# A change to a kernel

A Trainium2 kernel in Tile. Each change is traced through the code before it is run; then its result is given, and at the end why.

## The inputs

From the reference program:

~~~python
D_MODEL = 1024
BATCH = 1
SEQ = 256
DEPTH = 1
D_MIX = D_MODEL
ATT_HEADS = 8
ATT_KV_HEADS = 2
ATT_HEAD_DIM = D_MIX // 16
ATT_WIDTH = ATT_HEADS * ATT_HEAD_DIM
ATT_KV_WIDTH = ATT_KV_HEADS * ATT_HEAD_DIM
WINDOW = 128
MLSTM_HEADS = 4
MLSTM_WIDTH = D_MIX - ATT_WIDTH
MLSTM_HEAD_DIM = MLSTM_WIDTH // MLSTM_HEADS
MLSTM_CHUNK = 64
QK_CONV_WIDTH = 4
IN_COLS = ATT_WIDTH + 2 * ATT_KV_WIDTH + 4 * MLSTM_WIDTH + 2 * MLSTM_HEADS
X_HEADS = 4
X_HEAD_DIM = D_MODEL // X_HEADS
MEM_LEN = 256
D_FF = 2816
FFN_CONV_WIDTH = 3
RMS_EPS = 1e-6
NEG_BIG = -1e30
DEPTH_2 = 2
CHUNK = 64
N_A = max(1, DEPTH_2 // 2)
N_B = DEPTH_2 - N_A
GDN_HEADS = 8
GDN_HEAD_DIM = 128
GDN_WIDTH = GDN_HEADS * GDN_HEAD_DIM
CONV_WIDTH = 4
SB_HEADS = 16
SB_HEAD_DIM = 64
SB_WIDTH = SB_HEADS * SB_HEAD_DIM
Q_BLOCK = 128
EPS = 1e-6
_drawn_inputs = setup_inputs
def setup_inputs(seed=0):
    out = dict(first_inputs(seed))
    for name, value in second_inputs(seed + 1).items():
        if name != "x":
            out[name + "_2"] = value
    return out
def setup_inputs(seed=0):
    import zlib
    import numpy as np
    out = dict(_drawn_inputs(seed))
    spreads = {}
    factors = {'norm_mix_g': 6.434,
     'conv_qk_b': 8.0,
     'attn_sinks': 4.001,
     'norm_xattn_g': 8.0,
     'norm_mem_g': 8.0,
     'norm_ffn_g': 3.789,
     'conv_ffn_b': 5.439,
     'norm_final_g': 2.83,
     'norm_g_2': 8.0,
     'b_ada_2': 2.899,
     'a_log_a_2': 3.215,
     'o_gain_a_2': 8.0,
     'kv_norm_g_2': 8.0,
     'b_ada_kv_2': 8.0,
     'k_gain_2': 8.0,
     'q_gain_b_2': 8.0}
    for name, (base, spread) in spreads.items():
        noise = np.random.default_rng([zlib.crc32(name.encode()), seed]).standard_normal(out[name].shape)
        drawn = base * np.exp(spread * noise) if base else spread * noise
        out[name] = jnp.asarray(drawn.astype(out[name].dtype))
    for name, factor in factors.items():
        out[name] = (out[name] * factor).astype(out[name].dtype)
    return out
~~~

## The kernel

This version passes the check below. Parts that the changes do not touch are left out, as marked.

~~~python
import math
from contextlib import ExitStack
import numpy as np
import concourse.bass as bass
import concourse.tile as tile
from concourse import mybir
from concourse._compat import with_exitstack
F32 = mybir.dt.float32
F32R = mybir.dt.float32r
BF16 = mybir.dt.bfloat16
AF = mybir.ActivationFunctionType
ALU = mybir.AluOpType
AX = mybir.AxisListType
PSUM = bass.MemoryType.PSUM
P = 128
T = 256
D = 1024
KT = 8
# ... lines 19 to 28 left out
def _layout(inp):
# ... lines 30 to 35 left out
    w_main = np.concatenate([w_in[:, :512][:, perm], w_in[:, 512:2816]], axis=1)
    a["w_in"] = _chunks(w_main)
    a["wg_m"] = np.ascontiguousarray(w_in[:, 2816:2824].reshape(KT, P, 8).transpose(1, 0, 2))
    w_out = i["w_out"][0]
    a["w_out"] = _chunks(np.concatenate([w_out[:512][perm], w_out[512:]], axis=0))
    a["wq"] = _chunks(i["wq_x"][0])
    a["wkv"] = _chunks(i["wkv_x"][0])
    a["wo"] = _chunks(i["wo_x"][0])
    up = i["w_up"][0]
    up = np.stack([up[:, :DFF].reshape(D, 22, P), up[:, DFF:].reshape(D, 22, P)], axis=2)
    a["w_up"] = _chunks(np.ascontiguousarray(up.reshape(D, 2 * DFF)))
    a["w_down"] = np.ascontiguousarray(
# ... lines 48 to 54 stand in the diff
    a["w_in_a"] = _chunks(np.ascontiguousarray(w_a[:, :4096]))
    a["wg_a"] = np.ascontiguousarray(w_a[:, 4096:].reshape(KT, P, 16).transpose(1, 0, 2))
    a["w_out_a"] = _chunks(i["w_out_a_2"][0])
    a["w_kv"] = _chunks(i["w_kv_2"])
    a["w_in_b"] = _chunks(i["w_in_b_2"][0])
    a["w_out_b"] = _chunks(i["w_out_b_2"][0])
    vec = []
    pos = 0
    def put(name, arr):
        nonlocal pos
        vec.append(np.asarray(arr, np.float32))
# ... lines 66 to 91 left out
    put("a_log", np.tile(i["a_log_a_2"][0][None], (P, 1)))
# ... lines 93 to 102 left out
    def tput(name, arr):
        nonlocal pos2
        tab.append(np.asarray(arr, np.float32).reshape(P, -1))
        n = tab[-1].shape[1]
        _VEC[name] = (pos2, pos2 + n)
        pos2 += n
    tput("ident", np.eye(P))
    tput("ones", np.ones((P, P)))
    tput("bones", (r // 64 == c // 64))
    own = np.where(r >= c, r - c, 1e32)
    prev = np.where(c > r, r + P - c, 1e32)
    tput("dist", np.concatenate([own, prev, own], axis=1))
    tput("le", np.concatenate([(r <= c), np.ones((P, P))], axis=1))
    tput("gt", (r > c))
    tput("nge", -1.0 * (r >= c))
    tput("nones", -np.ones((P, P)))
# ... lines 119 to 126 stand in the diff
    tput("ohc", ohc)
    tput("mgt", np.where(r > c, NEG, 0.0))
    tput("mge", np.where(r >= c, NEG, 0.0))
    a["tab"] = np.ascontiguousarray(np.concatenate(tab, axis=1))
    return a
@with_exitstack
def body(ctx: ExitStack, tc: tile.TileContext, a, out, dbg=None):
    nc = tc.nc
    cp = ctx.enter_context(tc.tile_pool(name="cp", bufs=1))
    wp = ctx.enter_context(tc.tile_pool(name="wp", bufs=3))
    bp = ctx.enter_context(tc.tile_pool(name="bp", bufs=11))
    sp = ctx.enter_context(tc.tile_pool(name="sp", bufs=3))
    pm = ctx.enter_context(tc.tile_pool(name="pm", bufs=3, space=PSUM))
    pq = ctx.enter_context(tc.tile_pool(name="pq", bufs=5, space=PSUM))
    uid = [0]
    def nm(s):
        uid[0] += 1
        return f"{s}{uid[0]}"
    def big(dt=F32, shape=(P, KT, T)):
        return bp.tile(list(shape), dt, tag="big", name=nm("big"))
    def psm():
# ... lines 148 to 160 stand in the diff
    vec = cp.tile(list(a["vec"].shape), F32, name="vec")
    tab = cp.tile(list(a["tab"].shape), F32, name="tab")
    xT = big()
    memT = big()
# ... lines 165 to 171 stand in the diff
    def vr(name):
        s, e = _VEC[name]
        return vec[:, s:e]
    def tb(name, j=0, n=P):
        s = _VEC[name][0]
        return tab[:, s + j * n:s + (j + 1) * n]
    ident = tb("ident")
    ones = tb("ones")
    onec = ones[:, 0:1]
    mk16 = cp.tile([P, 3, P], BF16, name="mk16")
# ... lines 182 to 190 stand in the diff
        for s in (slice(0, h), slice(h, kt)):
            m = s.stop - s.start
            hi = wp.tile([P, m, n], F32R, tag="whi", name=nm("whi"), bufs=4)
            lo = wp.tile([P, m, n], F32R, tag="wlo", name=nm("wlo"), bufs=4)
            S.activation(hi, raw[:, s, :], AF.Copy)
            V.tensor_tensor(lo, raw[:, s, :], hi.bitcast(F32), op=ALU.subtract)
            out += [(hi[:, k, :], lo[:, k, :]) for k in range(m)]
        return out
    def split(src, hi, lo):
        S.activation(hi, src, AF.Copy)
        V.tensor_tensor(lo, src, hi.bitcast(F32), op=ALU.subtract)
    def proj(src, hh, n=2):
        wt = weights(src, KT, n * P)
        ps = psm()
        for k in range(KT):
            whi, wlo = wt[k]
            for m in range(n):
                ms = slice(m * P, (m + 1) * P)
                mm(ps[:, m, :], lhsT=whi[:, ms], rhs=hh[0][:, k, :],
                   start=(k == 0 and m == 0), stop=False, skip_group_check=True)
                mm(ps[:, m, :], lhsT=whi[:, ms], rhs=hh[1][:, k, :],
                   start=False, stop=False, skip_group_check=True)
                mm(ps[:, m, :], lhsT=wlo[:, ms], rhs=hh[0][:, k, :],
                   start=False, stop=(k == KT - 1), skip_group_check=True)
        return ps
    def proj_tok(src, hh):
        wt = weights(src, KT, T)
        ps = psm()
        for k in range(KT):
            whi, wlo = wt[k]
            for t in range(2):
                q = slice(t * P, (t + 1) * P)
                mm(ps[:, t, :], lhsT=hh[0][:, k, q], rhs=whi,
                   start=(k == 0 and t == 0), stop=False, skip_group_check=True)
                mm(ps[:, t, :], lhsT=hh[0][:, k, q], rhs=wlo,
                   start=False, stop=False, skip_group_check=True)
                mm(ps[:, t, :], lhsT=hh[1][:, k, q], rhs=whi,
                   start=False, stop=(k == KT - 1), skip_group_check=True)
        return ps
    def rstd(ss, n, shape=(P, T), tag=None, bufs=1):
        w = int(np.prod(shape[1:]))
        own = None if w in GEN else "rstd%d" % w
# ... lines 233 to 250 stand in the diff
        for k in range(KT):
            t = sm((P, T))
            V.tensor_scalar(t, x[:, k, :], vc(g, k), None, op0=ALU.mult)
            split(t, hi[:, k, :], lo[:, k, :])
        return hi, lo
    def bc2(ap):
# ... lines 257 to 291 stand in the diff
        ps = proj(a["wkv"][c], hm)
        V.tensor_tensor(kxT[:, 2 * c:2 * c + 2, :], ps, bc2(rm), op=ALU.mult)
    ssx = sumsq(xT)
    rx = rstd(ssx, D, tag="rs", bufs=2)
    hx = (big(F32R), big(F32R))
    for k in range(KT):
        t = sm((P, T))
        V.scalar_tensor_tensor(t, xT[:, k, :], vc("g_mix", k), rx, op0=ALU.mult, op1=ALU.mult)
        split(t, hx[0][:, k, :], hx[1][:, k, :])
    m1 = big()
    aqT, akT = m1[:, 0:4, :], m1[:, 4, :]
    av = m1[:, 5, :].rearrange("p (t n) -> p t n", t=2)
    mqk = big()
    m2 = big()
    mv = m2[:, 0:4, :].rearrange("p (t c) n -> p t (c n)", t=2)
    sg = m2[:, 4:8, :]
    for c in range(2):
        ps = proj(a["w_in"][c], hx)
        S.activation(aqT[:, 2 * c:2 * c + 2, :], ps, AF.Copy)
    wt = weights(a["w_in"][2], KT, T)
    ps = psm()
    pv = psq((P, 2, P))
    for k in range(KT):
        whi, wlo = wt[k]
        for i, (w, h) in enumerate(((whi, 0), (whi, 1), (wlo, 0))):
            mm(ps[:, 0, :], lhsT=w[:, 0:P], rhs=hx[h][:, k, :],
               start=(k == 0 and i == 0), stop=(k == KT - 1 and i == 2))
        for t in range(2):
            for i, (w, h) in enumerate(((whi, 0), (wlo, 0), (whi, 1))):
                mm(pv[:, t, :], lhsT=hx[h][:, k, t * P:(t + 1) * P], rhs=w[:, P:2 * P],
                   start=(k == 0 and i == 0 and t == 0), stop=(k == KT - 1 and i == 2),
                   skip_group_check=True)
    S.activation(akT, ps[:, 0, :], AF.Copy)
    S.activation(av, pv, AF.Copy)
    gw = cp.tile([P, KT, 8], F32, name="gw")
    nc.scalar.dma_start(out=gw, in_=a["wg_m"])
# ... lines 328 to 335 stand in the diff
            S.activation(y, ps, AF.Identity, scale=vc(names + str(taps - 1), j), bias=vc(bias, j))
        for s in range(1, taps):
            V.scalar_tensor_tensor(y[:, s:], ps[:, :T - s], vc(names + str(taps - 1 - s), j),
                                   y[:, s:], op0=ALU.mult, op1=ALU.add)
        return y
    for c in range(4):
# ... lines 342 to 354 stand in the diff
            for i, (w, h) in enumerate(((gwh, 0), (gwh, 1), (gwl, 0))):
                mm(pif[:, g, :], lhsT=w[:, k, g * 4:g * 4 + 4], rhs=hx[h][:, k, :],
                   start=(k == 0 and i == 0), stop=(k == KT - 1 and i == 2))
    rows_ = big()
    gi, gf, ge, gB, gG, gm = (rows_[0:4, i, :] for i in range(6))
    gA, gn, rd = gi, gf, ge
    one4 = ones[0:4, 0:1].to_broadcast([4, T])
# ... lines 362 to 375 stand in the diff
        PE.transpose(pac[:, t, :], gA[:, t * P:(t + 1) * P], ident[0:4, 0:4])
    acol = sm((P, 2, 4), "acol")
    V.tensor_copy(acol, pac)
    cat = (big(F32R), big(F32R))
    mx = sm((P, 8, 2), "mx")
    nmx = sm((P, 8, 2), "nmx")
    es = sm((P, 8, 2), "es")
    den = sm((P, 8, 2), "den")
    tscs = [big(F32, (P, 4, 384)) for _ in range(2)]
    tsc = [tscs[h // 4][:, h % 4, :] for h in range(8)]
    for h in range(8):
        j, b = h % 4, (h // 4) * 64
        bs = slice(b, b + 64)
        pss = psq((P, 384))
        mm(pss[:, 0:P], lhsT=aqT[bs, j, 0:P], rhs=akT[bs, 0:P], start=True, stop=True)
        mm(pss[:, P:384], lhsT=aqT[bs, j, P:T], rhs=akT[bs, :], start=True, stop=True)
        V.scalar_tensor_tensor(tsc[h], tb("dist", 0, 384), -8.0 * 2.0 ** -(h + 1), pss,
                               op0=ALU.mult, op1=ALU.add)
        V.tensor_reduce(mx[:, h, 0:1], tsc[h][:, 0:P], axis=AX.X, op=ALU.max)
        V.tensor_reduce(mx[:, h, 1:2], tsc[h][:, P:384], axis=AX.X, op=ALU.max)
    sk = vr("sinks").unsqueeze(2).to_broadcast([P, 8, 2])
# ... lines 397 to 406 stand in the diff
    pos = {}
    for h in [0, 4, 1, 5, 2, 6, 3, 7]:
        j, b = h % 4, (h // 4) * 64
        bs = slice(b, b + 64)
        for n, q in ((0, slice(0, P)), (1, slice(P, 384))):
            V.tensor_scalar(tsc[h][:, q], tsc[h][:, q], den[:, h, n:n + 1], None, op0=ALU.mult)
        pt = psq((P, 384))
        for q in range(3):
            PE.transpose(pt[:, q * P:(q + 1) * P], tsc[h][:, q * P:(q + 1) * P], ident)
        pT = sm((P, 384))
        S.activation(pT, pt, AF.Copy)
        if b == 0:
            pos[j] = psq((P, T))
        po = pos[j]
        mm(po[bs, :], lhsT=av[:, 0, bs], rhs=pT[:, 0:T], start=True, stop=False)
        mm(po[bs, P:T], lhsT=av[:, 1, bs], rhs=pT[:, T:384], start=False, stop=True)
        if b:
            split(po, cat[0][:, j, :], cat[1][:, j, :])
    def onehot(h):
        o = sm((16, P), "oh", bufs=3)
        G.tensor_copy(o, ident[0:16, h:h + 1].to_broadcast([16, P]))
        return o
    pd = psq((4, T))
    for h in range(4):
        pe = psq((P, 384))
        oh = onehot(h)[0:4]
        mm(pe[:, 0:T], lhsT=oh, rhs=gn, start=True, stop=False, skip_group_check=True)
        mm(pe[:, T:384], lhsT=oh, rhs=gn[:, P:T], start=False, stop=False, skip_group_check=True)
# ... lines 435 to 442 stand in the diff
        s2 = sm((P, 384))
        V.scalar_tensor_tensor(s2, pss, 128.0 ** -0.5, W, op0=ALU.mult, op1=ALU.mult)
        pn = psq((P, T))
        hs = slice(h * P, (h + 1) * P)
        mm(pn, lhsT=mv[:, 0, hs], rhs=s2[:, 0:T], start=True, stop=False)
        mm(pn[:, P:T], lhsT=mv[:, 1, hs], rhs=s2[:, T:384], start=False, stop=True)
        oc = tb("ohc", h, 4)
        mm(pd, lhsT=oc, rhs=s2[:, 0:T], start=(h == 0), stop=False)
        mm(pd[:, P:T], lhsT=oc, rhs=s2[:, T:384], start=False, stop=(h == 3))
        V.tensor_tensor(sg[:, h, :], pn, sg[:, h, :], op=ALU.mult)
    S.activation(rd, pd, AF.Abs)
    V.tensor_tensor(rd, rd, gm, op=ALU.max)
    V.reciprocal(rd, rd)
    for h in range(4):
        pb = psq((P, T))
        mm(pb, lhsT=onehot(h)[0:4], rhs=rd, start=True, stop=True)
        t2 = sm((P, T))
        V.tensor_tensor(t2, sg[:, h, :], pb, op=ALU.mult)
        split(t2, cat[0][:, 4 + h, :], cat[1][:, 4 + h, :])
    for c in range(4):
        ps = proj_tok(a["wkv"][4 + c], hm)
        for t in range(2):
            V.tensor_scalar(vx[:, t, c * T:(c + 1) * T], ps[:, t, :], rmc[:, t:t + 1], None, op0=ALU.mult)
    def residual(src, hh, x):
        xn = big()
        for c in range(4):
            ps = proj(src[c], hh)
            V.tensor_tensor(xn[:, 2 * c:2 * c + 2, :], ps, x[:, 2 * c:2 * c + 2, :], op=ALU.add)
# ... lines 471 to 476 stand in the diff
    for c in range(4):
        ps = proj(a["wq"][c], hq)
        V.tensor_tensor(qxT[:, 2 * c:2 * c + 2, :], ps, bc2(rq), op=ALU.mult)
    cat2 = (big(F32R), big(F32R))
    for h in range(4):
        PT = sm((P, 2, T))
        for n in range(2):
            q = slice(n * P, (n + 1) * P)
            pss = psq((P, T))
            for d in range(2):
                mm(pss, lhsT=qxT[:, 2 * h + d, q], rhs=kxT[:, 2 * h + d, :], start=(d == 0), stop=(d == 1))
            m1 = sm((P, 3), "xm", bufs=3)
# ... lines 489 to 495 stand in the diff
            for m in range(2):
                PE.transpose(pt[:, m, :], p[:, m * P:(m + 1) * P], ident)
            S.activation(PT[:, :, q], pt, AF.Copy)
        for d in range(2):
            po = psq((P, T))
            cs = slice(h * 256 + d * P, h * 256 + (d + 1) * P)
            for m in range(2):
                mm(po, lhsT=vx[:, m, cs], rhs=PT[:, m, :], start=(m == 0), stop=(m == 1))
# ... lines 504 to 509 stand in the diff
    ul = [big(F32R) for _ in range(3)]
    for m in range(22):
        ps = proj(a["w_up"][m], hf)
# ... lines 513 to 519 stand in the diff
    x3 = big()
    for m in range(8):
        ps = psm()
        n = 0
        for hf_ in range(2):
            wt = weights(a["w_down"][2 * m + hf_], 11, P)
            for k in range(11):
                whi, wlo = wt[k]
                kk = hf_ * 11 + k
                for w, u in ((whi, uh), (whi, ul), (wlo, uh)):
                    mm(ps[:, 0, :], lhsT=w, rhs=u[kk // 8][:, kk % 8, :], start=(n == 0), stop=(n == 65))
# ... lines 531 to 541 stand in the diff
        V.scalar_tensor_tensor(y0[:, k, :], x3[:, k, :], vc("g_fin", k), r3, op0=ALU.mult, op1=ALU.mult)
    dump("x1", y0)
    def modulated(x, r, mg, sh):
        hi, lo = big(F32R), big(F32R)
        for k in range(KT):
            t = sm((P, T))
            V.scalar_tensor_tensor(t, x[:, k, :], mg[:, k:k + 1], r, op0=ALU.mult, op1=ALU.mult)
            V.tensor_scalar(t, t, sh[:, k:k + 1], None, op0=ALU.add)
            split(t, hi[:, k, :], lo[:, k, :])
        return hi, lo
    ry = rstd(sumsq(y0), D, tag="rs", bufs=2)
    ha = modulated(y0, ry, mg0, sh0)
    gwa = cp.tile([P, KT, 16], F32, name="gwa")
    nc.scalar.dma_start(out=gwa, in_=a["wg_a"])
    gwah = cp.tile([P, KT, 16], F32R, name="gwah")
    gwal = cp.tile([P, KT, 16], F32R, name="gwal")
    split(gwa, gwah, gwal)
    pg = psq((P, 2, 16))
    for t in range(2):
        for k in range(KT):
            for i, (w, h) in enumerate(((gwah, 0), (gwal, 0), (gwah, 1))):
                mm(pg[:, t, :], lhsT=ha[h][:, k, t * P:(t + 1) * P], rhs=w[:, k, :],
                   start=(k == 0 and i == 0), stop=(k == KT - 1 and i == 2))
# ... lines 565 to 602 stand in the diff
    V.tensor_tensor(rows[:, :, 8:16], rn[:, :, 8:16], beta, op=ALU.mult)
    prow = psq((16, 2, P))
    for t in range(2):
        PE.transpose(prow[:, t, :], rows[:, t, :], ident)
    rowT = sm((16, T), "rowT")
    V.tensor_copy(rowT, prow)
    AT_ = [big(F32, (P, 4, 384)) for _ in range(2)]
# ... lines 610 to 633 stand in the diff
        pe = psq((P, 384))
        mm(pe[:, 0:T], lhsT=gt, rhs=g0[:, 0:T], start=True, stop=False, skip_group_check=True)
        mm(pe[:, P:T], lhsT=ones, rhs=g0[:, T:384], start=False, stop=False, skip_group_check=True)
        mm(pe[:, T:384], lhsT=gt, rhs=g0[:, T:384], start=False, stop=False, skip_group_check=True)
# ... lines 638 to 699 stand in the diff
        Y1 = Ys[(2 * h + 1) // GB][:, (2 * h + 1) % GB, :]
        pv = psq((P, 3, P))
        vn = sm((P, 3, P))
        mm(pv[:, 0, :], lhsT=Y0, rhs=bV[:, 0, h, :], start=True, stop=True)
        S.activation(vn[:, 0, :], pv[:, 0, :], AF.Copy)
        mm(pv[:, 1, :], lhsT=U[h][:, P:T], rhs=vn[:, 0, :], start=True, stop=True)
        V.tensor_tensor(vn[:, 1, :], bV[:, 1, h, :], pv[:, 1, :], op=ALU.subtract)
        mm(pv[:, 2, :], lhsT=Y1, rhs=vn[:, 1, :], start=True, stop=True)
        S.activation(vn[:, 2, :], pv[:, 2, :], AF.Copy)
        po = psq((P, T))
        mm(po, lhsT=vn[:, 0, :], rhs=AT[h][:, 0:T], start=True, stop=False)
        mm(po[:, P:T], lhsT=vn[:, 2, :], rhs=AT[h][:, T:384], start=False, stop=True)
        sq = sm((P, T))
        S.activation(sq, po, AF.Square)
        pr = psq((P, T))
        mm(pr, lhsT=ones, rhs=sq, start=True, stop=True)
        r = rstd(pr, 128.0)
        t1 = sm((P, T))
        V.scalar_tensor_tensor(t1, po, vc("o_gain"), r, op0=ALU.mult, op1=ALU.mult)
        V.tensor_tensor(t1, t1, zs[:, h, :], op=ALU.mult)
        split(t1, cat3[0][:, h, :], cat3[1][:, h, :])
    y1 = big()
    for c in range(4):
        ps = proj(a["w_out_a"][c], cat3)
        for m in range(2):
            k = 2 * c + m
# ... lines 726 to 747 stand in the diff
        for c in range(4):
            ps = proj(src[c], hh)
            sq = sm((P, 2, T))
            S.activation(sq, ps, AF.Square)
            pr = psq((P, 2, T))
            mm(pr, lhsT=bones, rhs=sq, start=True, stop=True)
            r = rstd(pr, 64.0, (P, 2, T))
            V.scalar_tensor_tensor(o[:, 2 * c:2 * c + 2, :], ps, vc(gain), r, op0=ALU.mult, op1=ALU.mult)
            if scale is not None:
                V.tensor_scalar(o[:, 2 * c:2 * c + 2, :], o[:, 2 * c:2 * c + 2, :], scale, None, op0=ALU.mult)
        return o
    kb_ = headnorm([a["w_kv"][c] for c in range(4)], hk, "k_gain", None)
    qb_ = headnorm([a["w_in_b"][c] for c in range(4)], hb, "q_gain", 0.125)
    vb = big(F32, (P, 2, D))
# ... lines 762 to 797 stand in the diff
        for m in range(2):
            k = 2 * c + m
            V.scalar_tensor_tensor(o[:, m, :], ps[:, m, :], gt1[:, k:k + 1], y1[:, k, :],
                                   op0=ALU.mult, op1=ALU.add)
        nc.sync.dma_start(out=out[:, 2 * c:2 * c + 2, :], in_=o)
def kernel(**inputs):
# ... lines 804 to 815 left out
~~~

## The check

Each version is built for the chip and then run in the instruction-level simulator with its race detector on. The run must end, and the outputs must be finite and agree with the reference within bounds. A version can fail by a data race, a semaphore race, a deadlock, NaN or inf, wrong values, a read of memory that it has not written, or a refusal by the build. The simulator fills memory that was never written with NaN and refuses most reads of bytes that still belong to an earlier tile. Tile gives a tile its slot at its first write; tiles of one tag take their slots in the order in which the code first writes them, while other ready work may be reordered; a deadlock over slots is found when the kernel is built.

## Change 1, to the kernel above

~~~diff
--- before.py
+++ after.py
@@ -48,7 +48,7 @@
         i["w_down"][0].reshape(2, 11, P, 8, P).transpose(3, 0, 2, 1, 4).reshape(16, P, 11, P))
     def ada(w):
         n = w.shape[1] // D
-        return w.reshape(4, 2, P, n, D).transpose(3, 0, 2, 1, 4)
+        return w.reshape(KT, P, n, D).transpose(2, 0, 1, 3)
     a["w_ada"] = np.ascontiguousarray(np.concatenate(
         [ada(i["w_ada_2"][0]), ada(i["w_ada_kv_2"]), ada(i["w_ada_2"][1])], axis=0))
     w_a = i["w_in_a_2"][0]
@@ -119,8 +119,10 @@
     lv = []
     for l in range(7):
         b = 1 << l
-        lv.append(((r // (2 * b)) == (c // (2 * b))) & ((r % (2 * b)) < b) & ((c % (2 * b)) >= b))
-    tput("lev", np.concatenate(lv, axis=1))
+        m = ((r // (2 * b)) == (c // (2 * b))) & ((r % (2 * b)) < b) & ((c % (2 * b)) >= b)
+        lv.append(m if l == 0 else m.T)
+    tput("lev0", lv[0])
+    tput("levT", np.concatenate(lv[1:], axis=1))
     ohc = np.zeros((P, 4, 4))
     for h in range(4):
         ohc[:, h, h] = 1.0
@@ -148,13 +150,30 @@
         return pm.tile([P, 2, T], F32, tag="pm", name=nm("pm"))
     def psq(shape=(P, 512)):
         return pq.tile(list(shape), F32, tag="pq", name=nm("pq"))
-    GEN = {256: ("s1", 9), 384: ("s15", 7), 512: ("s2", 5)}
+    GEN = {256: ("s1", 8), 384: ("s15", 6), 512: ("s2", 5)}
     def sm(shape, tag=None, dt=F32, bufs=1):
         if tag is None:
             tag, bufs = GEN[int(np.prod(shape[1:]))]
         return sp.tile(list(shape), dt, tag=tag, name=nm(tag), bufs=bufs)
     V, S, G, PE = nc.vector, nc.scalar, nc.gpsimd, nc.tensor
     mm = PE.matmul
+    SETS = {AF.Exp: "natural_log_exp_and_others", AF.Ln: "natural_log_exp_and_others",
+            AF.Silu: "silu_and_others", AF.Sigmoid: "sigmoid_and_others"}
+    phase = {"set": None, "load": None, "ops": []}
+    NOSYNC = mybir.DependencyInfo(mybir.DependencyClass.NoSync, mybir.DependencyReason.DATA)
+    def act(out, in_, func, **kw):
+        want = SETS.get(func)
+        if want is None:
+            return S.activation(out, in_, func, **kw)
+        if phase["set"] != want:
+            ld = S.preload_act_table_set(want)
+            for p in phase["ops"] or ([phase["load"]] if phase["load"] else []):
+                tc.add_manual_dep(ld.ins, p.ins.name, NOSYNC, reason="table order")
+            phase.update(set=want, load=ld, ops=[])
+        i = S.activation(out, in_, func, **kw)
+        tc.add_manual_dep(i.ins, phase["load"].ins.name, NOSYNC, reason="table order")
+        phase["ops"].append(i)
+        return i
     def dump(name, ap):
         if dbg is not None and name in dbg:
             nc.sync.dma_start(out=dbg[name], in_=ap)
@@ -165,7 +184,7 @@
     nc.sync.dma_start(out=memT, in_=a["memT"])
     nc.scalar.dma_start(out=vec, in_=a["vec"])
     nc.scalar.dma_start(out=tab, in_=a["tab"])
-    nc.sync.dma_start(out=xT, in_=a["xT"])
+    nc.scalar.dma_start(out=xT, in_=a["xT"])
     def vc(name, j=0):
         s = _VEC[name][0]
         return vec[:, s + j:s + j + 1]
@@ -182,9 +201,13 @@
     V.tensor_copy(mk16[:, 0, :], ident)
     V.tensor_copy(mk16[:, 1, :], tb("mgt"))
     V.tensor_copy(mk16[:, 2, :], tb("mge"))
+    tri = cp.tile([P, 2, P], F32R, name="tri")
+    V.tensor_copy(tri[:, 0, :], tb("nge"))
+    V.tensor_copy(tri[:, 1, :], tb("nones"))
+    nge, nones = tri[:, 0, :], tri[:, 1, :]
     id16, mgt16, mge16 = mk16[:, 0, :], mk16[:, 1, :], mk16[:, 2, :]
     def weights(src, kt, n):
-        raw = wp.tile([P, kt, n], F32, tag="raw", name=nm("raw"), bufs=4)
+        raw = wp.tile([P, kt, n], F32, tag="raw", name=nm("raw"), bufs=3)
         nc.sync.dma_start(out=raw, in_=src)
         h = (kt + 1) // 2
         out = []
@@ -233,18 +256,25 @@
         v, y, t = (sm(shape, own and own + x) for x in "vyt")
         r = sm(shape, tag, bufs=bufs) if tag else v
         V.tensor_scalar(v, ss, 1.0 / n, EPS, op0=ALU.mult, op1=ALU.add)
-        S.activation(y, v, AF.Ln)
-        S.activation(y, y, AF.Exp, scale=-0.5)
+        act(y, v, AF.Ln)
+        act(y, y, AF.Exp, scale=-0.5)
         V.tensor_tensor(t, y, y, op=ALU.mult)
         V.scalar_tensor_tensor(t, t, -0.5, v, op0=ALU.mult, op1=ALU.mult)
         V.scalar_tensor_tensor(r, t, 1.5, y, op0=ALU.add, op1=ALU.mult)
         return r
-    def sumsq(x, sq=None):
+    def sumsq(x):
         ss = psq((P, T))
-        for k in range(KT):
-            s = sm((P, T)) if sq is None else sq[:, k, :]
+        acc = sm((P, T), "ssacc", bufs=2)
+        G.tensor_tensor(acc, x[:, 0, :], x[:, 0, :], op=ALU.mult)
+        for k in range(1, KT - 2):
+            s = sm((P, T))
+            G.tensor_tensor(s, x[:, k, :], x[:, k, :], op=ALU.mult)
+            G.tensor_tensor(acc, acc, s, op=ALU.add)
+        mm(ss, lhsT=ones, rhs=acc, start=True, stop=False)
+        for k in (KT - 2, KT - 1):
+            s = sm((P, T))
             S.activation(s, x[:, k, :], AF.Square)
-            mm(ss, lhsT=ones, rhs=s, start=(k == 0), stop=(k == KT - 1))
+            mm(ss, lhsT=ones, rhs=s, start=False, stop=(k == KT - 1))
         return ss
     def gained(x, g):
         hi, lo = big(F32R), big(F32R)
@@ -257,35 +287,39 @@
         return ap.unsqueeze(1).to_broadcast([P, 2, T])
     def ada_gemv(i, bias):
         acc = sm((P, D), "acc")
-        for kk in range(4):
-            raw = wp.tile([P, 2, D], F32, tag="raw", name=nm("raw"), bufs=4)
-            nc.sync.dma_start(out=raw, in_=a["w_ada"][i, kk])
-            for q in range(2):
-                k = kk * 2 + q
-                if k == 0:
-                    V.tensor_scalar(acc, raw[:, q, :], cact[:, 0:1], None, op0=ALU.mult)
-                else:
-                    V.scalar_tensor_tensor(acc, raw[:, q, :], cact[:, k:k + 1], acc,
-                                           op0=ALU.mult, op1=ALU.add)
-        ps = psq((P, 8))
-        for j in range(8):
-            mm(ps[:, j:j + 1], lhsT=acc[:, j * P:(j + 1) * P], rhs=onec,
-               start=(j == 0), stop=True, skip_group_check=True)
+        for k in range(KT):
+            raw = acc if k == 0 else wp.tile([P, D], F32, tag="araw", name=nm("araw"), bufs=2)
+            nc.sync.dma_start(out=raw, in_=a["w_ada"][i, k])
+            G.tensor_tensor(raw, raw, cact[:, k:k + 1].to_broadcast([P, D]), op=ALU.mult)
+            if k:
+                G.tensor_tensor(acc, acc, raw, op=ALU.add)
         o = cp.tile([P, 8], F32, name=nm("mod"))
-        V.tensor_tensor(o, ps, bias, op=ALU.add)
+        for q in range(2):
+            pt = psq((P, 4, P))
+            for j in range(4):
+                PE.transpose(pt[:, j, :], acc[:, (4 * q + j) * P:(4 * q + j + 1) * P], ident)
+            V.tensor_reduce(o[:, 4 * q:4 * q + 4], pt, axis=AX.X, op=ALU.add)
+        V.tensor_tensor(o, o, bias, op=ALU.add)
         return o
     cact = cp.tile([P, 8], F32, name="cact")
-    S.activation(cact, vr("c"), AF.Silu)
-    sqm = big()
-    ssm = sumsq(memT, sqm)
+    act(cact, vr("c"), AF.Silu)
+    hm = gained(memT, "g_mem")
+    ssm = psq((P, T))
+    sa = sm((P, T), "ssacc", bufs=2)
+    for k in range(KT):
+        if k == 0:
+            S.activation(sa, memT[:, 0, :], AF.Square)
+        else:
+            t = sm((P, T))
+            S.activation(t, memT[:, k, :], AF.Square)
+            V.tensor_tensor(sa, sa, t, op=ALU.add)
+    mm(ssm, lhsT=ones, rhs=sa, start=True, stop=True)
     rm = rstd(ssm, D, tag="rs", bufs=2)
     pc = psq((P, 2))
     for t in range(2):
-        for k in range(KT):
-            mm(pc[:, t:t + 1], lhsT=sqm[:, k, t * P:(t + 1) * P], rhs=onec,
-               start=(k == 0), stop=(k == KT - 1))
+        mm(pc[:, t:t + 1], lhsT=sa[:, t * P:(t + 1) * P], rhs=onec, start=(t == 0), stop=True,
+           skip_group_check=True)
     rmc = rstd(pc, D, (P, 2), tag="rmc")
-    hm = gained(memT, "g_mem")
     kxT = big()
     vx = big(F32, (P, 2, D))
     for c in range(4):
@@ -328,8 +362,8 @@
     gwh = cp.tile([P, KT, 8], F32R, name="gwh")
     gwl = cp.tile([P, KT, 8], F32R, name="gwl")
     split(gw, gwh, gwl)
-    def conv(ps, taps, names, j, bias=None):
-        y = sm((P, T))
+    def conv(ps, taps, names, j, bias=None, out=None):
+        y = sm((P, T)) if out is None else out
         if bias is None:
             S.activation(y, ps, AF.Identity, scale=vc(names + str(taps - 1), j))
         else:
@@ -342,13 +376,13 @@
         ps = proj(a["w_in"][3 + c], hx)
         for m in range(2):
             y = conv(ps[:, m, :], 4, "cqk", 2 * c + m, "cqkb")
-            S.activation(mqk[:, 2 * c + m, :], y, AF.Silu)
+            act(mqk[:, 2 * c + m, :], y, AF.Silu)
     for c in range(2):
         ps = proj_tok(a["w_in"][7 + c], hx)
         S.activation(mv[:, :, c * T:(c + 1) * T], ps, AF.Copy)
     for c in range(2):
         ps = proj(a["w_in"][9 + c], hx)
-        S.activation(sg[:, 2 * c:2 * c + 2, :], ps, AF.Sigmoid)
+        act(sg[:, 2 * c:2 * c + 2, :], ps, AF.Sigmoid)
     pif = psq((4, 2, T))
     for g in range(2):
         for k in range(KT):
@@ -362,14 +396,14 @@
     V.tensor_scalar(gi, pif[:, 0, :], vc("b_g", 0)[0:4], None, op0=ALU.add)
     V.tensor_scalar(gf, pif[:, 1, :], vc("b_g", 1)[0:4], None, op0=ALU.add)
     S.activation(ge, gf, AF.Abs)
-    S.activation(ge, ge, AF.Exp, scale=-1.0)
-    S.activation(ge, ge, AF.Ln, bias=1.0)
+    act(ge, ge, AF.Exp, scale=-1.0)
+    act(ge, ge, AF.Ln, bias=1.0)
     V.scalar_tensor_tensor(ge, gf, 0.0, ge, op0=ALU.min, op1=ALU.subtract)
     V.tensor_tensor_scan(gB, one4, ge, 0.0, op0=ALU.mult, op1=ALU.add)
     V.tensor_tensor(gA, gi, gB, op=ALU.subtract)
     V.tensor_tensor_scan(gG, gA, gA, 0.0, op0=ALU.max, op1=ALU.max)
     V.tensor_tensor(gm, gB, gG, op=ALU.add)
-    S.activation(gm, gm, AF.Exp, scale=-1.0)
+    act(gm, gm, AF.Exp, scale=-1.0)
     V.tensor_scalar(gn, gG, -1.0, None, op0=ALU.mult)
     pac = psq((P, 2, 4))
     for t in range(2):
@@ -397,10 +431,10 @@
     V.scalar_tensor_tensor(nmx, mx, 0.125, sk, op0=ALU.mult, op1=ALU.max)
     V.tensor_tensor(es, sk, nmx, op=ALU.subtract)
     V.tensor_scalar(nmx, nmx, -1.0, None, op0=ALU.mult)
-    S.activation(es, es, AF.Exp)
+    act(es, es, AF.Exp)
     for h in range(8):
         for n, q in ((0, slice(0, P)), (1, slice(P, 384))):
-            S.activation(tsc[h][:, q], tsc[h][:, q], AF.Exp, scale=0.125,
+            act(tsc[h][:, q], tsc[h][:, q], AF.Exp, scale=0.125,
                          bias=nmx[:, h, n:n + 1], accum_out=den[:, h, n:n + 1])
     V.tensor_tensor(den, den, es, op=ALU.add)
     V.reciprocal(den, den)
@@ -435,8 +469,8 @@
         mm(pe[:, 0:P], lhsT=id16, rhs=mgt16, start=False, stop=False, skip_group_check=True)
         mm(pe[:, T:384], lhsT=id16, rhs=mgt16, start=False, stop=True, skip_group_check=True)
         W = sm((P, 384))
-        S.activation(W[:, 0:T], pe[:, 0:T], AF.Exp, bias=acol[:, 0, h:h + 1])
-        S.activation(W[:, T:384], pe[:, T:384], AF.Exp, bias=acol[:, 1, h:h + 1])
+        act(W[:, 0:T], pe[:, 0:T], AF.Exp, bias=acol[:, 0, h:h + 1])
+        act(W[:, T:384], pe[:, T:384], AF.Exp, bias=acol[:, 1, h:h + 1])
         pss = psq((P, 384))
         mm(pss[:, 0:T], lhsT=mqk[:, 4 + h, 0:P], rhs=mqk[:, h, :], start=True, stop=True)
         mm(pss[:, T:384], lhsT=mqk[:, 4 + h, P:T], rhs=mqk[:, h, P:T], start=True, stop=True)
@@ -471,6 +505,11 @@
         return xn
     x1 = residual(a["w_out"], cat, xT)
     dump("x_mix", x1)
+    sh0 = ada_gemv(0, vr("b_ada0")[:, 0:8])
+    sc0 = ada_gemv(1, vr("b_ada0")[:, 8:16])
+    gt0 = ada_gemv(2, vr("b_ada0")[:, 16:24])
+    mg0 = cp.tile([P, 8], F32, name="mg0")
+    V.scalar_tensor_tensor(mg0, sc0, 1.0, vr("g_a"), op0=ALU.add, op1=ALU.mult)
     hq = gained(x1, "g_x")
     rq = rstd(sumsq(x1), D, tag="rs", bufs=2)
     qxT = big()
@@ -489,7 +528,7 @@
             V.tensor_reduce(m1[:, 0:1], pss, axis=AX.X, op=ALU.max)
             V.tensor_scalar(m1[:, 0:1], m1[:, 0:1], -0.0625, None, op0=ALU.mult)
             p = sm((P, T))
-            S.activation(p, pss, AF.Exp, scale=0.0625, bias=m1[:, 0:1], accum_out=m1[:, 1:2])
+            act(p, pss, AF.Exp, scale=0.0625, bias=m1[:, 0:1], accum_out=m1[:, 1:2])
             V.reciprocal(m1[:, 2:3], m1[:, 1:2])
             V.tensor_scalar(p, p, m1[:, 2:3], None, op0=ALU.mult)
             pt = psq((P, 2, P))
@@ -504,6 +543,15 @@
             split(po, cat2[0][:, 2 * h + d, :], cat2[1][:, 2 * h + d, :])
     x2 = residual(a["wo"], cat2, x1)
     dump("x_xattn", x2)
+    shk = ada_gemv(3, vr("b_adakv")[:, 0:8])
+    sck = ada_gemv(4, vr("b_adakv")[:, 8:16])
+    sh1 = ada_gemv(5, vr("b_ada1")[:, 0:8])
+    sc1 = ada_gemv(6, vr("b_ada1")[:, 8:16])
+    gt1 = ada_gemv(7, vr("b_ada1")[:, 16:24])
+    mgk = cp.tile([P, 8], F32, name="mgk")
+    V.scalar_tensor_tensor(mgk, sck, 1.0, vr("g_kv"), op0=ALU.add, op1=ALU.mult)
+    mg1 = cp.tile([P, 8], F32, name="mg1")
+    V.scalar_tensor_tensor(mg1, sc1, 1.0, vr("g_b"), op0=ALU.add, op1=ALU.mult)
     hf = gained(x2, "g_ffn")
     rf = rstd(sumsq(x2), D, tag="rs", bufs=2)
     uh = [big(F32R) for _ in range(3)]
@@ -513,7 +561,7 @@
         p = sm((P, 2, T))
         V.tensor_tensor(p, ps, bc2(rf), op=ALU.mult)
         y = conv(p[:, 0, :], 3, "cff", m, "cffb")
-        S.activation(y, y, AF.Silu)
+        act(y, y, AF.Silu)
         t = sm((P, T))
         G.tensor_tensor(t, y, p[:, 1, :], op=ALU.mult)
         split(t, uh[m // 8][:, m % 8, :], ul[m // 8][:, m % 8, :])
@@ -531,11 +579,6 @@
                     n += 1
         V.tensor_tensor(x3[:, m, :], ps[:, 0, :], x2[:, m, :], op=ALU.add)
     dump("x_ffn", x3)
-    sh0 = ada_gemv(0, vr("b_ada0")[:, 0:8])
-    sc0 = ada_gemv(1, vr("b_ada0")[:, 8:16])
-    gt0 = ada_gemv(2, vr("b_ada0")[:, 16:24])
-    mg0 = cp.tile([P, 8], F32, name="mg0")
-    V.scalar_tensor_tensor(mg0, sc0, 1.0, vr("g_a"), op0=ALU.add, op1=ALU.mult)
     r3 = rstd(sumsq(x3), D, tag="rs", bufs=2)
     y0 = big()
     for k in range(KT):
@@ -565,38 +608,38 @@
     def gc(tag, n=8):
         return sm((P, 2, n), tag)
     beta, ga, gx_, gdec = gc("beta"), gc("ga"), gc("gx_"), gc("gdec")
-    S.activation(beta, pg[:, :, 0:8], AF.Exp, scale=-1.0)
+    act(beta, pg[:, :, 0:8], AF.Exp, scale=-1.0)
     V.tensor_scalar(beta, beta, 1.0, None, op0=ALU.add)
     V.reciprocal(beta, beta)
     dtb = vr("dt_b").unsqueeze(1).to_broadcast([P, 2, 8])
     V.tensor_tensor(ga, pg[:, :, 8:16], dtb, op=ALU.add)
     S.activation(gx_, ga, AF.Abs)
-    S.activation(gx_, gx_, AF.Exp, scale=-1.0)
-    S.activation(gx_, gx_, AF.Ln, bias=1.0)
+    act(gx_, gx_, AF.Exp, scale=-1.0)
+    act(gx_, gx_, AF.Ln, bias=1.0)
     V.scalar_tensor_tensor(ga, ga, 0.0, gx_, op0=ALU.max, op1=ALU.add)
     ea = sm((P, 8), "ea")
-    S.activation(ea, vr("a_log"), AF.Exp)
+    act(ea, vr("a_log"), AF.Exp)
     V.scalar_tensor_tensor(gdec, ga, -1.0, ea.unsqueeze(1).to_broadcast([P, 2, 8]),
                            op0=ALU.mult, op1=ALU.mult)
     qkv = [big(), big(), big()]
     pn = psq((P, 2, 16))
-    for c in range(12):
+    def qkv_chunk(c):
         ps = proj(a["w_in_a"][c], ha)
         for m in range(2):
             j = 2 * c + m
-            y = conv(ps[:, m, :], 4, "ca", j)
             d = qkv[j // 8][:, j % 8, :]
-            S.activation(d, y, AF.Silu)
+            conv(ps[:, m, :], 4, "ca", j, out=d)
             if j < 16:
+                act(d, d, AF.Silu)
                 sq = sm((P, T))
                 G.tensor_tensor(sq, d, d, op=ALU.mult)
                 for t in range(2):
                     mm(pn[:, t, j:j + 1], lhsT=sq[:, t * P:(t + 1) * P], rhs=onec,
-                       start=(t == 0 and j == 0), stop=True, skip_group_check=True)
-    zs = big()
-    for c in range(4):
-        ps = proj(a["w_in_a"][12 + c], ha)
-        S.activation(zs[:, 2 * c:2 * c + 2, :], ps, AF.Silu)
+                       start=(t == 0 and first[0]), stop=True, skip_group_check=True)
+                    first[0] = False
+    first = [True]
+    for c in (4, 5, 6, 7, 0, 1, 2, 3):
+        qkv_chunk(c)
     rn = rstd(pn, 1.0, (P, 2, 16), tag="rn")
     rows = gc("rows", 16)
     V.tensor_scalar(rows[:, :, 0:8], rn[:, :, 0:8], 128.0 ** -0.5, None, op0=ALU.mult)
@@ -610,24 +653,10 @@
     U_ = [big(F32, (P, 4, 384)) for _ in range(2)]
     AT = [AT_[h // 4][:, h % 4, :] for h in range(8)]
     U = [U_[h // 4][:, h % 4, :] for h in range(8)]
-    bV = big(F32, (P, 2, 8, P))
     le = tb("le", 0, 256)
     gt = tb("gt")
     for h in range(8):
-        qT, kT, vT = (qkv[i][:, h, :] for i in range(3))
-        pt = psq((P, 2, P))
-        for t in range(2):
-            PE.transpose(pt[:, t, :], vT[:, t * P:(t + 1) * P], ident)
-        for t in range(2):
-            S.activation(bV[:, t, h, :], pt[:, t, :], AF.Copy, scale=beta[:, t, h:h + 1])
-        kb = sm((P, T))
-        pb = psq((P, T))
-        mm(pb, lhsT=onehot(h), rhs=rowT, start=True, stop=True)
-        qn = sm((P, T))
-        V.tensor_tensor(qn, qT, pb, op=ALU.mult)
-        pb = psq((P, T))
-        mm(pb, lhsT=onehot(8 + h), rhs=rowT, start=True, stop=True)
-        V.tensor_tensor(kb, kT, pb, op=ALU.mult)
+        qT, kT = (qkv[i][:, h, :] for i in range(2))
         g0 = sm((P, 384))
         G.tensor_tensor(g0[:, 0:T], le, gdec[:, 0, h:h + 1].to_broadcast([P, T]), op=ALU.mult)
         G.tensor_tensor(g0[:, T:384], le[:, 0:P], gdec[:, 1, h:h + 1].to_broadcast([P, P]), op=ALU.mult)
@@ -638,62 +667,82 @@
         mm(pe[:, 0:P], lhsT=id16, rhs=mgt16, start=False, stop=False, skip_group_check=True)
         mm(pe[:, T:384], lhsT=id16, rhs=mgt16, start=False, stop=True, skip_group_check=True)
         dec = sm((P, 384))
-        S.activation(dec, pe, AF.Exp)
-        for src, dst in ((kb, U), (qn, AT)):
+        act(dec, pe, AF.Exp)
+        for dst, src, r0 in ((U, kT, 8), (AT, qT, 0)):
+            pb = psq((P, T))
+            mm(pb, lhsT=onehot(r0 + h), rhs=rowT, start=True, stop=True)
+            n = sm((P, T))
+            V.tensor_tensor(n, src, pb, op=ALU.mult)
             ps = psq((P, 384))
-            mm(ps[:, 0:T], lhsT=kT[:, 0:P], rhs=src, start=True, stop=True)
-            mm(ps[:, T:384], lhsT=kT[:, P:T], rhs=src[:, P:T], start=True, stop=True)
+            mm(ps[:, 0:T], lhsT=kT[:, 0:P], rhs=n, start=True, stop=True)
+            mm(ps[:, T:384], lhsT=kT[:, P:T], rhs=n[:, P:T], start=True, stop=True)
             V.scalar_tensor_tensor(dst[h][:, 0:T], ps[:, 0:T], rn[:, 0, 8 + h:9 + h], dec[:, 0:T],
                                    op0=ALU.mult, op1=ALU.mult)
             V.scalar_tensor_tensor(dst[h][:, T:384], ps[:, T:384], rn[:, 1, 8 + h:9 + h], dec[:, T:384],
                                    op0=ALU.mult, op1=ALU.mult)
+    for c in range(8, 12):
+        qkv_chunk(c)
+    act(qkv[2], qkv[2], AF.Silu)
+    bV = big(F32, (P, 2, 8, P))
+    for h in range(8):
+        pt = psq((P, 2, P))
+        for t in range(2):
+            PE.transpose(pt[:, t, :], qkv[2][:, h, t * P:(t + 1) * P], ident)
+        for t in range(2):
+            V.tensor_scalar(bV[:, t, h, :], pt[:, t, :], beta[:, t, h:h + 1], None, op0=ALU.mult)
     NG, GB = 4, 4
-    lev = [tb("lev", l) for l in range(7)]
-    blk = [(h, t) for h in range(8) for t in range(2)]
     X_, Y_ = big(F32, (P, NG, GB, P)), big(F32, (P, NG, GB, P))
     Xs = [X_[:, g] for g in range(NG)]
     Ys = [Y_[:, g] for g in range(NG)]
+    blk = [(h, t) for h in range(8) for t in range(2)]
     def ublk(i):
         h, t = blk[i]
         return U[h][:, 0:P] if t == 0 else U[h][:, T:384]
     for g in range(NG):
         for q in range(GB):
-            t = sm((P, P), "y1", bufs=2)
-            G.tensor_tensor(t, ublk(g * GB + q), lev[0], op=ALU.mult)
+            t = sm((P, P), "y1", bufs=1)
+            G.tensor_tensor(t, ublk(g * GB + q), tb("lev0"), op=ALU.mult)
             G.tensor_tensor(Ys[g][:, q, :], ident, t, op=ALU.subtract)
         px = psq((P, GB, P))
         for q in range(GB):
             PE.transpose(px[:, q, :], Ys[g][:, q, :], ident)
         S.activation(Xs[g], px, AF.Copy)
-    T2_ = [big(F32, (P, 4, GB, P)) for _ in range(3)]
-    for t in T2_:
-        G.memset(t, 0.0)
-    T2 = {(l, i): T2_[(l - 1) // 2][:, (l - 1) % 2 * 2 + i] for l in range(1, 7) for i in range(2)}
+    zs = big()
+    zc = [0]
+    def z_chunk():
+        c = zc[0]
+        if c < 4:
+            ps = proj(a["w_in_a"][12 + c], ha)
+            S.activation(zs[:, 2 * c:2 * c + 2, :], ps, AF.Copy)
+            zc[0] += 1
     for l in range(1, 7):
         b = 1 << l
+        mk = tb("levT", l - 1).unsqueeze(1).to_broadcast([P, GB, P])
+        t2s, pys, pxs = {}, {}, {}
         for g in range(NG):
-            W = sm((P, GB, P))
+            pt = psq((P, GB, P))
             for q in range(GB):
-                G.tensor_tensor(W[:, q, :], ublk(g * GB + q), lev[l], op=ALU.mult)
-            def fh(ap, half):
-                return ap.rearrange("p (n two b) -> p n two b", two=2, b=b)[:, :, half, :]
-            pt = psq((P, GB, 64))
+                mm(pt[:, q, :], lhsT=ublk(g * GB + q), rhs=Xs[g][:, q, :], start=True, stop=True)
+            t2s[g] = sm((P, GB, P))
+            V.tensor_tensor(t2s[g], pt, mk, op=ALU.mult)
+        for g in range(NG):
+            if l < 6:
+                px = psq((P, GB, P))
+                for q in range(GB):
+                    mm(px[:, q, :], lhsT=Ys[g][:, q, :], rhs=t2s[g][:, q, :], start=True, stop=True)
+                xv, pv = (v.rearrange("p g (n two b) -> p (g n) two b", two=2, b=b)[:, :, 0, :]
+                          for v in (Xs[g], px))
+            py = psq((P, GB, P))
             for q in range(GB):
-                mm(pt[:, q, :], lhsT=W[:, q, :], rhs=fh(Xs[g][:, q, :], 0), start=True, stop=True)
-            t2 = T2[l, g % 2]
-            S.activation(t2.rearrange("p g (n two b) -> p (g n) two b", two=2, b=b)[:, :, 0, :],
-                         pt.rearrange("p g (n b) -> p (g n) b", b=b), AF.Copy)
-            py = psq((P, GB, 64))
-            for q in range(GB):
-                mm(py[:, q, :], lhsT=t2[:, q, :], rhs=fh(Ys[g][:, q, :], 1), start=True, stop=True)
+                mm(py[:, q, :], lhsT=t2s[g][:, q, :], rhs=Ys[g][:, q, :], start=True, stop=True)
             if l < 6:
-                px = psq((P, GB, 64))
-                for q in range(GB):
-                    mm(px[:, q, :], lhsT=Ys[g][:, q, :], rhs=fh(t2[:, q, :], 0), start=True, stop=True)
-                xv = Xs[g].rearrange("p g (n two b) -> p (g n) two b", two=2, b=b)[:, :, 0, :]
-                V.tensor_tensor(xv, xv, px.rearrange("p g (n b) -> p (g n) b", b=b), op=ALU.subtract)
-            yv = Ys[g].rearrange("p g (n two b) -> p (g n) two b", two=2, b=b)[:, :, 1, :]
-            V.tensor_tensor(yv, yv, py.rearrange("p g (n b) -> p (g n) b", b=b), op=ALU.subtract)
+                V.tensor_tensor(xv, xv, pv, op=ALU.subtract)
+            yv, pv = (v.rearrange("p g (n two b) -> p (g n) two b", two=2, b=b)[:, :, 1, :]
+                      for v in (Ys[g], py))
+            V.tensor_tensor(yv, yv, pv, op=ALU.subtract)
+    for _ in range(4):
+        z_chunk()
+    act(zs, zs, AF.Silu)
     cat3 = (big(F32R), big(F32R))
     for h in range(8):
         Y0 = Ys[(2 * h) // GB][:, (2 * h) % GB, :]
@@ -726,22 +775,13 @@
             V.scalar_tensor_tensor(y1[:, k, :], ps[:, m, :], gt0[:, k:k + 1], y0[:, k, :],
                                    op0=ALU.mult, op1=ALU.add)
     dump("x_gdn", y1)
-    shk = ada_gemv(3, vr("b_adakv")[:, 0:8])
-    sck = ada_gemv(4, vr("b_adakv")[:, 8:16])
-    sh1 = ada_gemv(5, vr("b_ada1")[:, 0:8])
-    sc1 = ada_gemv(6, vr("b_ada1")[:, 8:16])
-    gt1 = ada_gemv(7, vr("b_ada1")[:, 16:24])
-    mgk = cp.tile([P, 8], F32, name="mgk")
-    V.scalar_tensor_tensor(mgk, sck, 1.0, vr("g_kv"), op0=ALU.add, op1=ALU.mult)
-    mg1 = cp.tile([P, 8], F32, name="mg1")
-    V.scalar_tensor_tensor(mg1, sc1, 1.0, vr("g_b"), op0=ALU.add, op1=ALU.mult)
     r1 = rstd(sumsq(y1), D, tag="rs", bufs=2)
     hk = modulated(y1, r1, mgk, shk)
     hb = modulated(y1, r1, mg1, sh1)
     zb = big()
     for c in range(4):
         ps = proj(a["w_in_b"][4 + c], hb)
-        S.activation(zb[:, 2 * c:2 * c + 2, :], ps, AF.Silu)
+        act(zb[:, 2 * c:2 * c + 2, :], ps, AF.Silu)
     bones = tb("bones")
     def headnorm(src, hh, gain, scale):
         o = big()
@@ -762,36 +802,54 @@
     for c in range(4):
         ps = proj_tok(a["w_kv"][4 + c], hk)
         S.activation(vb[:, :, c * T:(c + 1) * T], ps, AF.Copy)
-    nge, nones = tb("nge"), tb("nones")
     cat4 = (big(F32R), big(F32R))
-    for h in range(16):
-        j, b = h // 2, (h % 2) * 64
-        bs = slice(b, b + 64)
-        pl = psq((P, 384))
-        mm(pl[:, 0:T], lhsT=kb_[bs, j, 0:P], rhs=qb_[bs, j, :], start=True, stop=False, skip_group_check=True)
-        mm(pl[:, T:384], lhsT=kb_[bs, j, P:T], rhs=qb_[bs, j, P:T], start=False, stop=False, skip_group_check=True)
-        mm(pl[:, 0:P], lhsT=id16, rhs=mge16, start=False, stop=False, skip_group_check=True)
-        mm(pl[:, T:384], lhsT=id16, rhs=mge16, start=False, stop=True, skip_group_check=True)
-        e = sm((P, 384))
-        S.activation(e, pl, AF.Abs)
-        S.activation(e, e, AF.Exp, scale=-1.0)
-        S.activation(e, e, AF.Ln, bias=1.0)
-        spl = sm((P, 384))
-        V.scalar_tensor_tensor(spl, pl, 0.0, e, op0=ALU.max, op1=ALU.add)
-        mm(pl[:, 0:T], lhsT=nge, rhs=spl[:, 0:T], start=False, stop=False, skip_group_check=True)
-        mm(pl[:, P:T], lhsT=nones, rhs=spl[:, T:384], start=False, stop=False, skip_group_check=True)
-        mm(pl[:, T:384], lhsT=nge, rhs=spl[:, T:384], start=False, stop=True, skip_group_check=True)
-        w = sm((P, 384))
-        S.activation(w, pl, AF.Exp)
-        if b == 0:
-            po = psq((P, T))
-        vs = slice(h * 64, (h + 1) * 64)
-        mm(po[bs, :], lhsT=vb[:, 0, vs], rhs=w[:, 0:T], start=True, stop=False)
-        mm(po[bs, P:T], lhsT=vb[:, 1, vs], rhs=w[:, T:384], start=False, stop=True)
-        if b:
-            t1 = sm((P, T))
-            V.tensor_tensor(t1, po, zb[:, j, :], op=ALU.mult)
-            split(t1, cat4[0][:, j, :], cat4[1][:, j, :])
+    for j, par in [(j, par) for j in range(0, 8, 2) for par in range(2)]:
+        bs = slice(par * 64, par * 64 + 64)
+        pa = psq((P, 2, T))
+        pb = psq((P, 2, P))
+        for i in range(2):
+            mm(pa[:, i, :], lhsT=kb_[bs, j + i, 0:P], rhs=qb_[bs, j + i, :],
+               start=(i == 0), stop=False, skip_group_check=True)
+            mm(pb[:, i, :], lhsT=kb_[bs, j + i, P:T], rhs=qb_[bs, j + i, P:T],
+               start=(i == 0), stop=False, skip_group_check=True)
+        mk = mge16.unsqueeze(1).to_broadcast([P, 2, P])
+        mm(pa[:, :, 0:P], lhsT=id16, rhs=mk, start=False, stop=False, skip_group_check=True)
+        mm(pb, lhsT=id16, rhs=mk, start=False, stop=False, skip_group_check=True)
+        em = big(F32, (P, 2, 768))
+        e, m = em[:, 0, :], em[:, 1, :]
+        V.tensor_scalar(m[:, 0:512], pa, 0.0, None, op0=ALU.max)
+        V.tensor_scalar(m[:, 512:768], pb, 0.0, None, op0=ALU.max)
+        V.scalar_tensor_tensor(e[:, 0:512], m[:, 0:512], -2.0, pa, op0=ALU.mult, op1=ALU.add)
+        V.scalar_tensor_tensor(e[:, 512:768], m[:, 512:768], -2.0, pb, op0=ALU.mult, op1=ALU.add)
+        act(e, e, AF.Exp)
+        act(e, e, AF.Ln, bias=1.0)
+        G.tensor_tensor(m, m, e, op=ALU.add)
+        sp2 = big(F32R, (P, 2, 768))
+        shi, slo = sp2[:, 0, :], sp2[:, 1, :]
+        S.activation(shi, m, AF.Copy)
+        V.tensor_tensor(slo, m, shi.bitcast(F32), op=ALU.subtract)
+        for last, x in ((False, shi), (True, slo)):
+            xa = x[:, 0:512].rearrange("p (i t) -> p i t", i=2)
+            xb = x[:, 512:768].rearrange("p (i t) -> p i t", i=2)
+            mm(pa, lhsT=nge, rhs=xa, start=False, stop=False, skip_group_check=True)
+            mm(pa[:, :, P:T], lhsT=nones, rhs=xb, start=False, stop=last, skip_group_check=True)
+            mm(pb, lhsT=nge, rhs=xb, start=False, stop=last, skip_group_check=True)
+        w = e
+        act(w[:, 0:512], pa, AF.Exp)
+        act(w[:, 512:768], pb, AF.Exp)
+        if par == 0:
+            po = psm()
+        for i in range(2):
+            h = 2 * (j + i) + par
+            vs = slice(h * 64, (h + 1) * 64)
+            mm(po[bs, i, :], lhsT=vb[:, 0, vs], rhs=w[:, i * T:(i + 1) * T],
+               start=(i == 0), stop=False, skip_group_check=True)
+            mm(po[bs, i, P:T], lhsT=vb[:, 1, vs], rhs=w[:, 512 + i * P:512 + (i + 1) * P],
+               start=False, stop=True, skip_group_check=True)
+        if par:
+            t1 = sm((P, 2, T))
+            V.tensor_tensor(t1, po, zb[:, j:j + 2, :], op=ALU.mult)
+            split(t1, cat4[0][:, j:j + 2, :], cat4[1][:, j:j + 2, :])
     for c in range(4):
         ps = proj(a["w_out_b"][c], cat4)
         o = sm((P, 2, T))
~~~

### Trace

1. Hunks in order.
- `ada`: `w_ada` becomes [n, 8, 128, 1024].
- Tables: `lev` becomes `lev0` plus six transposed masks `levT`.
- `GEN`: s1 9→8, s15 7→6. New `act` adds table preloads and NoSync edges.
- `xT` load moves to the scalar queue.
- New `tri` (F32R) holds `nge`, `nones`; `raw` bufs 4→3.
- `rstd` uses `act`. `sumsq` sums six squares on GpSimd in tag `ssacc`.
- `ada_gemv`: tags `acc`, `araw`, transposes, reduce. Memory norm goes through `sa`, `pc`; `hm` moves up.
- `conv` gains `out`. Silu, Sigmoid, Exp, Ln calls become `act`.
- The `ada_gemv` calls move to after `x1` and `x2`.
- GDN: chunk order, `pn` start flag, v, `bV` and `zs` delayed, inverse levels rewritten.
- Last attention: two heads per trip, `pa`, `pb` in pq, `po` in pm, `em`, `sp2` in big.

2. Does `ada_gemv` index the same rows? Old row: kk·256+q·128+p = k·128+p. New `reshape(KT, P, n, D)` gives k·128+p, scaled by `cact[:, k]`. At k=0 the DMA fills `acc` itself; k=1..7 add `araw`. The transpose gives pt[d, j, p], one 2 KiB bank, and the X reduce sums over p into `o[:, 4q+j]`, matching the old ones-matmul. Both halves of `o` are written before the bias add, and `cact` is written earlier. GpSimd touches SBUF only, each core on its own partitions.

3. `sumsq`: k=0 writes `acc`, k=1..5 add, k=6,7 go through ScalarE. Three matmuls run with start on the first only, so all eight squares are counted. For `pc`, t=0 has start=True. The Trainium skill, "PSUM — Partial Sum Buffer", states that such a matmul clears the written-bits of the bank on the quadrants it writes, and that a later matmul without the flag overwrites where the bit is clear. Column 1 at t=1 is therefore overwritten. For `pn`, the first call is c=4, j=8, t=0 with `first[0]` true; it turns false at once. The 32 columns (j=8..15, then 0..7) are each written once, and `rstd(pn…)` follows all of them.

4. Can the table edges form a cycle? Each call pairs a new instruction with an older one: load with previous ops, activation with its load. Read as "new waits for old", every edge points back in program order, so no cycle arises. The bodies of `preload_act_table_set` and `add_manual_dep` are not printed; the Trainium skill does not say which argument waits, nor does it list `silu_and_others`. This remains an open build risk, not a shown fault.

5. Do the slots suffice in program order? Tag big has 11.
- GDN head loop: y0, ha×2, qkv0, qkv1, AT_×2, U_×2 = 9.
- qkv0 and qkv1 die; qkv2 makes 8, `bV` 9; qkv2 dies, 8.
- Y_, X_ make 10. `zs` is first written after level 6, at most 11, and ha then dies.
- With cat3: y0, AT_×2, U_×2, bV, Y_, zs, cat3×2 = 10.
- Last block: y1, zb, kb_, qb_, vb, cat4×2, em, sp2 = 9; em and sp2 are 6144 B, under the 8192 B slot.
s2 holds four `t2s` of five slots. s15 holds g0 and dec of six. s1 peaks near five (sq, v, y, t, t1) of eight. pq holds at most pe, pb, ps, or px, py, or pa, pb, of five. `acc` and `y1` with one slot are read out before the next write. Each count fits.

6. SBUF change per partition, in KiB: raw −8, araw +8, s1 −1, s15 −1.5, ssacc +2, tri +1, y1 −0.5; the table keeps seven level masks. The net is zero.

7. v path: c=8..11 gives j=16..23, `conv` writes all of `qkv[2]` (activation over the full row, then shifted adds in place), one Silu follows, then transposes. `bV` takes one PSUM input and a pointer scalar from `beta`. `z_chunk` four times fills `zs[:, 0:8]` before its Silu. The loop pairs (U, kT, rows 8+h) and (AT, qT, rows h), as the old kb and qn did.

8. Is the masked product equal to the old one? pt[r,c] = Σk U[k,r]·X[k,c]. At level l, X is block-diagonal in blocks of b (l=1: 2-blocks from `lev0`). `levT` keeps r in the second half and c in the first half of one 2b block. Then k lies in c's b-block, exactly where the old `lev[l]` passed U[k,r]; elsewhere the mask gives the zeros the old memset gave. `tb("levT", l-1)` picks lv[l]. `px` = Yᵀ·t2 is used on half 0 and `py` = t2ᵀ·Y on half 1, and both sets of matmuls read `Ys[g]` before `yv` is updated. At l=6, b=64, n=1 and `px` is skipped. Four start=True matmuls per bank clear bits only, and nothing accumulates there.

9. Last attention, trips (0,0), (0,1) … (6,1). Heads h=2(j+i)+par: 0,2; 1,3; … 13,15, agreeing with old h = 2·block + parity.
- `pa` is 512 fp32, one bank; i=0 starts, i=1 overwrites, then the mask matmul adds on `pa[:, :, 0:P]` and `pb`, where the bits are set. Both i use the same row tile `bs`.
- e = pl − 2·max(pl,0) = −|pl|; m + ln(1+eᵉ) is the old `spl`.
- The three cumulative matmuls match the old three, once for hi and once for lo. Both operands are F32R; −1 and 0 are exact in `tri`, written before use.
- `w = e` overwrites after the GpSimd read; Tile tracks that write-after-read on `em`. The VectorE reads of `pa` come before the later matmuls under Tile's same-bank ordering.
- `po`: par=0, i=0 clears partitions 0–63 only, par=1 clears 64–127 only. i=1 overwrites columns 256–511, and `po[bs, i, P:T]` adds. The full read happens after par=1. The two halves are column tiles, which the same PSUM page allows in one bank.
- Offsets `i*T` and `512 + i*P` match the (i t) layout of `pa` and `pb`.

10. Operand legality. Each new VectorE op has at most one PSUM tensor input, with all SBUF inputs starting at partition 0. `m[:, 0:512]` against `pa` [P,2,256] covers 512 contiguous elements on both sides. The moving size of 512 is within the limit. The zero-step `mk` operand and the strided F32R output `pa[:, :, P:T]` keep partitions in dim 0, with even runs of 128; whether the builder adds further checks is not printed.

11. Weighing. No printed line shows a race, an unwritten read, a slot shortage or changed arithmetic. The riskiest new access is the shared bank `po`, closed by `start=(i == 0)` acting per quadrant of `bs`. What remains is a build refusal over the table-load calls or the new operand shapes, which rests on unseen builder code. The version is forecast to pass.

Verdict before the run: it passes the check (chance of passing: 62 in 100).

### Result

The version passed the check.

## Why change 1 passed

A near version failed with a data race:

~~~text
PsumBankConflict: PSUM bank conflict (core 0): PE WRITE(pq1463_9299) and the earlier PE WRITE(pq1463_9299) both use PSUM bank 5, partitions 0-31, and nothing orders them: the earlier instruction is PE instruction #5662 and engine PE is only synchronized with PE instructions through #5565. PSUM collision: two Tensor Engine matmuls from different row tiles (stationary operands at SBUF partitions 0 and 64, tiling mode 64x128) write the same PSUM bank quadrant (partitions 0-127 and 0-127) without ordering. The PE array runs different row tiles of one tiling mode concurrently; on trn2 this is NRT error 1004 (PSUM_COLLISION) at 4 or more fp32 columns per matmul and silently wrong sums at 1-2 colum [cut]
~~~

From that version to this one (the hunks that bear on the fault; one other is left out):

~~~diff
--- before.py
+++ after.py
@@ -804,11 +804,13 @@
         S.activation(vb[:, :, c * T:(c + 1) * T], ps, AF.Copy)
     cat4 = (big(F32R), big(F32R))
-    for j in range(8):
+    for j, par in [(j, par) for j in range(0, 8, 2) for par in range(2)]:
+        bs = slice(par * 64, par * 64 + 64)
         pa = psq((P, 2, T))
         pb = psq((P, 2, P))
         for i in range(2):
-            bs = slice(i * 64, i * 64 + 64)
-            mm(pa[:, i, :], lhsT=kb_[bs, j, 0:P], rhs=qb_[bs, j, :], start=(i == 0), stop=False, skip_group_check=True)
-            mm(pb[:, i, :], lhsT=kb_[bs, j, P:T], rhs=qb_[bs, j, P:T], start=(i == 0), stop=False, skip_group_check=True)
+            mm(pa[:, i, :], lhsT=kb_[bs, j + i, 0:P], rhs=qb_[bs, j + i, :],
+               start=(i == 0), stop=False, skip_group_check=True)
+            mm(pb[:, i, :], lhsT=kb_[bs, j + i, P:T], rhs=qb_[bs, j + i, P:T],
+               start=(i == 0), stop=False, skip_group_check=True)
         mk = mge16.unsqueeze(1).to_broadcast([P, 2, P])
         mm(pa[:, :, 0:P], lhsT=id16, rhs=mk, start=False, stop=False, skip_group_check=True)
~~~

The riskiest place is the score matmuls of the last attention block, where two heads share the one-bank tile `pa` (and `pb`). Their stationary operands `kb_[bs, …]` span 64 partitions, so `bs` picks the PE row tile. The rule comes from the Trainium skill, "PSUM — Partial Sum Buffer": different row tiles may not write one bank at the same time, and software must keep them apart; column tiles may share a bank.

The line that keeps it right is `bs = slice(par * 64, par * 64 + 64)`, set once per trip outside `for i in range(2)`. Blocks `j + i` then use one row tile per tile, and the other parity gets its own `pa` and `pb`.

The near version set `bs = slice(i * 64, i * 64 + 64)` inside the loop. The message names two PE writes to `pq1463_9299`, bank 5, with stationary operands at partitions 0 and 64; these are likely the i=0 and i=1 matmuls into `pa`. Message and skill page agree: status 1004 at four or more columns, and these matmuls write 256 or 128.

`po` is split by output partition, which is column tiling, and `start=(i == 0)` clears only the quadrants of `bs`. A run on the chip: not run.

The trace in hindsight. Step 9 decided it with "Both i use the same row tile `bs`", though in one line and without stating the rule; step 11 ranked `po` as riskiest, while the near version broke on a pq tile, likely `pa`.

Step 5 is false at "s1 peaks near five (sq, v, y, t, t1)": `sq` is last read by the `pr` matmul before `rstd` writes `v`, and `t1` is written after `y` and `t` are last read, so that place holds three at once. Step 10 is false in calling `pa[:, :, P:T]` an F32R output: `psq` allocates F32 tiles, and only that matmul's operands `nones` and `xb` are F32R.

The simulator pass settles the build doubts of steps 4 and 10 (table-load calls, zero-step `mk`, strided output), which rested on unprinted builder code.

To carry over. When a change packs several 64-partition matmuls into one PSUM tile, check that all their stationary operands start at the same SBUF partition; different row tiles of one tiling mode that write the same PSUM bank quadrant need separate banks or an explicit ordering, whereas different output partitions may share the bank.
